# A change to a kernel

A Trainium2 kernel in raw Bass. Each change is traced through the code before it is run; then its result is given, and at the end why.

## The inputs

From the reference program:

~~~python
D_MODEL = 1024
BATCH = 1
SEQ = 256
DEPTH = 1
DEC_BATCH = 1
DEC_SEQ = 64
PAST_LEN = 512
CHUNK = 64
N_META = 16
N_HEADS = 8
N_KV = 2
Q_PER_KV = N_HEADS // N_KV
HEAD_DIM = 64
D_ATTN = N_HEADS * HEAD_DIM
D_KV = N_KV * HEAD_DIM
WINDOW = 128
WIN_CHUNKS = WINDOW // CHUNK
ROPE_DIM = HEAD_DIM // 4
ROPE_THETA = 500000.0
D_RNN = D_MODEL
N_RNN_BLOCKS = 8
RNN_BLOCK = D_RNN // N_RNN_BLOCKS
CONV_W = 4
LRU_C = 8.0
N_GROUPS = 4
EXPERTS_PER_GROUP = 4
N_EXPERTS = N_GROUPS * EXPERTS_PER_GROUP
TOP_K_INNER = 2
D_EXPERT = 512
ALPHA = (2 * DEPTH) ** 0.25
BETA = (8 * DEPTH) ** -0.25
LN_EPS = 1e-5
D_IN = D_ATTN + 2 * D_KV + 2 * D_RNN + 2 * D_MODEL
IN_SPLITS = (D_ATTN, D_ATTN + D_KV, D_ATTN + 2 * D_KV, D_ATTN + 2 * D_KV + D_RNN, D_ATTN + 2 * D_KV + 2 * D_RNN)
kernel_name = 'hybrid_swa_sink_rglru_hmoe_stream_step'
~~~

The reference program's inputs, by name, type and shape:

~~~text
x_prompt: float32 [1, 256, 1024]
x_sample: float32 [1, 64, 1024]
cache_meta_k: float32 [1, 1, 16, 2, 64]
cache_meta_v: float32 [1, 1, 16, 2, 64]
cache_win_k: float32 [1, 1, 128, 2, 64]
cache_win_v: float32 [1, 1, 128, 2, 64]
state_conv: float32 [1, 1, 3, 1024]
state_h: float32 [1, 1, 1024]
meta_tokens: float32 [16, 1024]
ln_in_g: float32 [1024]
ln_in_b: float32 [1024]
w_in: float32 [1, 1024, 4864]
b_gate: float32 [1, 2048]
attn_sinks: float32 [1, 8]
conv_w: float32 [1, 4, 1024]
conv_b: float32 [1, 1024]
w_rg_a: float32 [1, 8, 128, 128]
b_rg_a: float32 [1, 1024]
w_rg_x: float32 [1, 8, 128, 128]
b_rg_x: float32 [1, 1024]
lru_lambda: float32 [1, 1024]
w_branch_attn: float32 [1, 512, 1024]
w_branch_rnn: float32 [1, 1024, 1024]
w_out: float32 [1, 1024, 1024]
ln1_g: float32 [1, 1024]
ln1_b: float32 [1, 1024]
w_group: float32 [1, 1024, 4]
b_group: float32 [1, 4]
w_router: float32 [1, 1024, 4, 4]
b_router: float32 [1, 4, 4]
w_gate: float32 [1, 16, 1024, 512]
w_up: float32 [1, 16, 1024, 512]
w_down: float32 [1, 16, 512, 1024]
ln2_g: float32 [1, 1024]
ln2_b: float32 [1, 1024]
~~~

## The kernel

This version passes the check below. Parts that the changes do not touch are left out, as marked.

~~~python
from contextlib import ExitStack
import numpy as np
import concourse.bass as bass
from concourse import mybir
F32 = mybir.dt.float32
I32 = mybir.dt.int32
ALU = mybir.AluOpType
ACT = mybir.ActivationFunctionType
AX_X = mybir.AxisListType.X
P = 128
D = 1024
KD = D // P
SEQ, DEC, META = 256, 64, 16
NTOK = SEQ + DEC
NALL = NTOK + META
CHUNK, WIN = 64, 128
NH, NKV, HD = 8, 2, 64
# ... lines 18 to 21 left out
LRU_C = 8.0
# ... lines 23 to 28 left out
NE = NG * EPG
FE = 512
KF = FE // P
TILE_ROWS = (128, 128, DEC + META)
OUT_ROWS = (128, 128, DEC)
TP = META + SEQ
# ... lines 35 to 45 stand in the diff
NUNIT = 32
C_XR = QKV
C_GR = C_XR + D
C_GL = C_GR + D
def const_layout():
    cols, at = {}, 0
# ... lines 52 to 54 left out
        cols[name] = (at, at + n)
        at += n
    return cols, at
CC, NCONST = const_layout()
# ... lines 59 to 92 left out
NVEC = _at
class Ring:
    def __init__(self, banks, full, free, names):
        self.banks, self.full, self.free = banks, full, free
# ... lines 97 to 103 left out
    def claim(self, eng, name):
        _, free, n = self.sems(name)
        if n >= 1:
            eng.wait_ge(free, n)
        return self.bank(name)
    def arrived(self, eng, name):
        full, _, n = self.sems(name)
# ... lines 111 to 113 left out
        _, free, n = self.sems(name)
        eng.wait_ge(free, n + 1)
    def f_full(self, name):
        return self.sems(name)[0]
# ... lines 118 to 121 left out
        self.eng, self.sem, self.n = eng, sem, 0
# ... lines 123 to 128 left out
def wait_past(eng, sem, n):
    if not (isinstance(n, int) and n == 0):
        eng.wait_ge(sem, n)
# ... lines 132 to 136 left out
def chunk_blocks(c):
# ... lines 138 to 140 left out
    out, at, end = [], 0, off + hi - lo
    while at < end:
        out.append((at, min(P, end - at)))
        at += P
# ... lines 145 to 154 stand in the diff
        m += [("r", c), ("i", c)]
    gr = iter(range(KD))
# ... lines 157 to 161 left out
        for _ in range(GR_AFTER[c]):
            m.append(("gr", next(gr)))
    for mm in range(KD):
# ... lines 165 to 172 left out
def build(nc, t, outs):
    (y_prompt, y_sample, meta_k, meta_v, win_k, win_v, conv_p, h_p, new_k, new_v, conv_s, h_s) = outs
    with ExitStack() as ctx:
        def sb(name, shape, dt=F32):
            return ctx.enter_context(nc.sbuf_tensor(name, shape, dt))
        def sem(name):
            return ctx.enter_context(nc.semaphore(name))
        EXP = KD * FE + KD * FE + KF * D
        slots = sb("expert_slots", [P, 3 * EXP])
        NWORK = 3 * D + KD * (NALL + META) + 2 * KD * NTOK + 4 * NTOK + 160
        work = sb("work", [P, NWORK])
        const = sb("const", [P, NCONST])
# ... lines 185 to 191 stand in the diff
            def take(self, *dims):
                n = int(np.prod(dims))
                ap = self.t[:, self.at:self.at + n]
                self.at += n
                assert self.at <= self.end, (self.at, self.end)
                if len(dims) == 2:
                    ap = ap.rearrange("p (a b) -> p a b", b=dims[1])
                if len(dims) == 3:
                    ap = ap.rearrange("p (a b c) -> p a b c", b=dims[1], c=dims[2])
                return ap
        def cst(name):
            return const[:, CC[name][0]:CC[name][1]]
        ident, before, ones = cst("ident"), cst("before"), cst("ones")
# ... lines 205 to 222 left out
        w_gate = [slots[:, i * EXP:i * EXP + KD * FE].rearrange("p (k f) -> p k f", f=FE) for i in range(3)]
        w_up = [slots[:, i * EXP + KD * FE:i * EXP + 2 * KD * FE].rearrange("p (k f) -> p k f", f=FE)
                for i in range(3)]
        w_down = [slots[:, i * EXP + 2 * KD * FE:(i + 1) * EXP].rearrange("p (k f) -> p k f", f=D)
# ... lines 227 to 231 left out
        attnT = area.take(4, NTOK)
        merged = area.take(KD, NTOK)
        z1T = rnnT
# ... lines 235 to 243 stand in the diff
        yg = [[fin.take(D) for _ in range(2)] for _ in range(3)]
        sm = Area(small, 0, 900)
        vrow = sm.take(P)
# ... lines 247 to 255 left out
        sp4, nsp4 = sm.take(KD), sm.take(KD)
        sp_t = [sm.take(KD) for _ in range(6)]
# ... lines 258 to 274 left out
        count_e, ov, ov_end, base = (rt.take(NE) for _ in range(4))
        ov_cmp, ov_exp = rt.take(NOV, NE), rt.take(NOV)
        eps = cst("eps")
        def vc(name, i, n=1):
            return vcol[:, VEC[name][0] + i:VEC[name][0] + i + n]
        banks = [ctx.enter_context(nc.psum_tensor(f"bank{i}", [P, 512], F32)) for i in range(8)]
# ... lines 281 to 287 stand in the diff
        lam_ready, lam_exp, cols_ready = sem("lam_ready"), sem("lam_exp"), sem("cols_ready")
        x_in = [sem(f"x_in{j}") for j in range(3)]
        norm_in = sem("norm_in")
        vec_in = sem("vec_in")
# ... lines 292 to 320 left out
        zeroed, zero_out = sem("zeroed"), sem("zero_out")
        ctrl_done = sem("ctrl_done")
        rows_scaled2 = sem("rows_scaled2")
        g_in = [sem(f"gate_in{i}") for i in range(3)]
# ... lines 325 to 341 stand in the diff
            elif u < U_RG:
                M.arrived(eng, ("xr", 2 * (u - U_XR) + 1))
# ... lines 344 to 351 left out
        def unit_loaded(eng, u):
# ... lines 353 to 355 left out
            eng.wait_ge(unit_in[u % RING], n)
        block = ctx.enter_context(nc.Block())
        @block.sync
        def _(sp):
            w_in = t["w_in"][0].rearrange("(k p) n -> p k n", p=P)
# ... lines 361 to 366 stand in the diff
            def unit(u):
                if u >= RING:
                    unit_consumed(sp, u - RING)
                dst, done = ring[u % RING], unit_in[u % RING]
                wide = dst.rearrange("p (k n) -> p k n", n=256)
                if u == U_RG:
                    half = dst.rearrange("p (w n e) -> p w n e", w=2, e=P)
                    sp.dma_start(half[:, 0], t["w_rg_a"][0].rearrange("n c e -> c n e")).then_inc(done, 16)
                    sp.dma_start(half[:, 1], t["w_rg_x"][0].rearrange("n c e -> c n e")).then_inc(done, 16)
                elif u < U_MERGE:
                    col = 256 * u if u < U_RG else C_GR + 256 * (u - U_GR)
                    sp.dma_start(wide, w_in[:, :, col:col + 256]).then_inc(done, 16)
                elif u < U_OUT:
                    mp, kind = divmod(u - U_MERGE, 4)
                    cols = slice(256 * mp, 256 * mp + 256)
                    if kind < 2:
                        col = C_GL + D * kind + 256 * mp
                        sp.dma_start(wide, w_in[:, :, col:col + 256]).then_inc(done, 16)
                    elif kind == 2:
                        for g in range(NKV):
                            src = w_pa[256 * g:256 * g + 256, cols].rearrange("(c d) n -> d c n", d=HD)
                            sp.dma_start(wide[HD * g:HD * g + HD, 0:4], src).then_inc(done, 16)
                    else:
                        sp.dma_start(wide, w_pr[:, cols].rearrange("(k p) n -> p k n", p=P)).then_inc(done, 16)
# ... lines 391 to 407 stand in the diff
            M.emptied(sp, ("PV", CHUNKS - 1))
            sp.wait_ge(tail_staged, 1)
            sp.wait_ge(kv_out, 16 * 6)
# ... lines 411 to 416 left out
            for u in range(NUNIT - RING, NUNIT):
                unit_consumed(sp, u)
# ... lines 419 to 435 stand in the diff
            sp.wait_ge(out_done, 48)
            sp.wait_ge(kv_out, 96)
# ... lines 438 to 444 stand in the diff
                pool.dma_start(vrow[a:b, :], src.rearrange(spec, p=P)).then_inc(vec_in, 16)
            for name, key in (("conv_b", "conv_b"), ("b_a", "b_rg_a"), ("b_x", "b_rg_x"), ("lam", "lru_lambda"),
                              ("b_gate", "b_gate")):
                a, b = VEC[name]
                pool.dma_start(vrow[a:b, :], t[key][0].rearrange("(c p) -> c p", p=P)).then_inc(vec_in, 16)
            a, b = VEC["state_h"]
            pool.dma_start(vrow[a:b, :], t["state_h"][0, 0].rearrange("(c p) -> c p", p=P)).then_inc(vec_in, 16)
            for h in range(2):
                src = t["attn_sinks"][0].rearrange("(c h) -> h c", h=2)[h:h + 1, :].to_broadcast([HD, 4])
                pool.dma_start(sink[HD * h:HD * h + HD, :], src, allow_slow_non_contiguous=True).then_inc(sink_in, 16)
            flat = "r h d -> r (h d)"
            pool.dma_start(kW, t["cache_win_k"][0, 0].rearrange(flat)).then_inc(cache_in, 16)
            pool.dma_start(vW, t["cache_win_v"][0, 0].rearrange(flat)).then_inc(cache_in, 16)
            pool.dma_start(kS[DEC:DEC + META, :], t["cache_meta_k"][0, 0].rearrange(flat)).then_inc(cache_in, 16)
# ... lines 459 to 471 stand in the diff
            for j in range(3):
                n = TILE_ROWS[j]
# ... lines 474 to 500 left out
            def gather(i, s):
                nc.gpsimd.indirect_dma_start(
                    out=xg[s][0:CAP, :], out_offset=None, in_=z1_dram[:, :],
                    in_offset=bass.IndirectOffsetOnAxis(ap=index_i[0:CAP, i:i + 1], axis=0)).then_inc(xg_in[s], 16)
            pool.wait_ge(route_done, 1)
            for i in range(NE):
                if i >= 3:
# ... lines 508 to 524 stand in the diff
                        out=yg[j][k][0:OUT_ROWS[j], :], out_offset=None, in_=y_dram[:, :],
                        in_offset=bass.IndirectOffsetOnAxis(ap=slot_i[0:OUT_ROWS[j], k, j:j + 1], axis=0))\
                        .then_inc(yg_in[j], 16)
# ... lines 528 to 536 stand in the diff
                    for k in range(4):
                        kk = 4 * h + k
                        mm = nc.tensor.transpose(b[:, k * P:k * P + n], rows[0:n, j, kk * P:kk * P + P], ident[0:n, 0:n])
                    mm.then_inc(S.f_full((kind, j, h)), 1)
# ... lines 541 to 544 left out
            for j in range(3):
# ... lines 546 to 548 left out
                for u in range(3):
# ... lines 550 to 552 left out
                    b = M.claim(pe, ("qkv", j, u))
                    for k in range(KD):
# ... lines 555 to 560 stand in the diff
                b = M.claim(pe, name)
                o = (c % 2) * P
                n = rhs(0).shape[-1]
                for k in range(kk):
                    mm = nc.tensor.matmul(b[:, 0:n], w[:, k, o:o + P], rhs(k), start=(k == 0), stop=(k == kk - 1))
                mm.then_inc(M.f_full(name), 1)
# ... lines 567 to 692 left out
            for i in range(3):
                mm = nc.tensor.matmul(b[:, NE * 3:NE * 4], ones, e_sum[:, i, :], start=(i == 0), stop=(i == 2))
            mm.then_inc(S.f_full("ranks"), 1)
            pe.wait_ge(selected, 1)
            b = S.claim(pe, "index")
            for k in range(2):
                for j in range(3):
                    mm = nc.tensor.matmul(b[0:CAP, 0:NITEM], rank_hot[:, k, CAP * j:CAP * j + CAP], item_hot[:, k, NITEM * j:NITEM * j + NITEM],
                                          start=(k == 0 and j == 0), stop=(k == 1 and j == 2))
            mm.then_inc(S.f_full("index"), 1)
# ... lines 703 to 752 stand in the diff
            step = Steps(act, act_step)
            run = nc.scalar.activation
            def norm_rows_load(g, b):
                for i, name in enumerate((g, b)):
                    row = t[name] if len(t[name].shape) == 2 else t[name].rearrange("(o d) -> o d", o=1)
                    act.dma_start(gb[:, i, :], row.to_broadcast([P, D])).then_inc(norm_in, 16)
            def deviation(i, j, n):
                act.wait_ge(var_ready, 3 * i + j + 1)
                run(rstd[0:n, j:j + 1], mv[0:n, j, 1:2], ACT.Sqrt, bias=eps[0:n, :], scale=1.0).then_inc(std_ready, 1)
            norm_rows_load("ln_in_g", "ln_in_b")
            act.wait_ge(const_in, 16)
            for j in range(3):
                deviation(0, j, TILE_ROWS[j])
            for j in range(3):
                n = TILE_ROWS[j]
                for h in range(2):
                    b = S.arrived(act, ("zT", j, h)).rearrange("p (k n) -> p k n", n=P)
                    if j == 2:
                        nc.scalar.copy(zT[:, 4 * h:4 * h + 4, 0:META], b[:, :, DEC:DEC + META])
                    at = META + P * j
                    nc.scalar.copy(zT[:, 4 * h:4 * h + 4, at:at + n], b[:, :, 0:n]).then_inc(S.f_free(("zT", j, h)), 1)
            act.wait_ge(lam_ready, 1)
            run(sp_t[1], sp_t[0], ACT.Exp, scale=-1.0).then_inc(lam_exp, 1)
            for j in range(3):
                n = TILE_ROWS[j]
                for u in range(3):
                    b = M.arrived(act, ("qkv", j, u))
                    if u < NKV:
                        dst = qkv[0:n, j, 0:NH * HD].rearrange("p (c g d) -> p g c d", g=NKV, d=HD)[:, u]
                        src = b[0:n, 0:256].rearrange("p (c d) -> p c d", d=HD)
                    else:
                        dst, src = qkv[0:n, j, NH * HD:QKV], b[0:n, 0:256]
                    nc.scalar.copy(dst, src).then_inc(M.f_free(("qkv", j, u)), 1)
            for c in range(KD):
                b = M.arrived(act, ("xr", c))
                nc.scalar.copy(xpad[:, c, GAP:GAP + TP], b[:, 0:TP])
                nc.scalar.copy(xpad[:, c, TP + 2 * GAP:XPAD], b[:, TP:NALL]).then_inc(M.f_free(("xr", c)), 1)
            for j in range(3):
                n = OUT_ROWS[j]
                b = M.arrived(act, ("QT", j)).rearrange("p (c x q) -> p x c q", c=4, q=CHUNK)
                for x in range(n // CHUNK):
                    cp = nc.scalar.copy(qT[:, 2 * j + x, :].rearrange("p (c q) -> p c q", q=CHUNK), b[:, x])
                cp.then_inc(M.f_free(("QT", j)), 1)
            b = M.arrived(act, "KT")
            nc.scalar.copy(kT, b[:, 0:NALL]).then_inc(M.f_free("KT"), 1)
            b = M.arrived(act, "KS")
            nc.scalar.copy(kTs, b[:, 0:WIN + DEC + META]).then_inc(M.f_free("KS"), 1)
            act.wait_ge(cols_ready, 1)
# ... lines 801 to 863 left out
            turned(2)
# ... lines 865 to 893 stand in the diff
        def _(dve):
            step = Steps(dve, dve_step)
            V = nc.vector
            tt, stt, ts = V.tensor_tensor, V.scalar_tensor_tensor, V.tensor_scalar
            def alone(inst):
                step(inst)
                step.settle()
            def moments(j, n):
                for h in range(2):
                    step(V.bn_stats(stats[0:n, j, 6 * h:6 * h + 6], rows[0:n, j, 512 * h:512 * h + 512]))
                step.settle()
                V.bn_aggr(mv[0:n, j, :], stats[0:n, j, :]).then_inc(var_ready, 1)
            def normed(i, j, n):
                dve.wait_ge(std_ready, 3 * i + j + 1)
                alone(V.reciprocal(rstd[0:n, j:j + 1], rstd[0:n, j:j + 1]))
                dve.wait_ge(var_ready, 3 * i + j + 1)
                alone(ts(rows[0:n, j, :], rows[0:n, j, :], mv[0:n, j, 0:1], rstd[0:n, j:j + 1], ALU.subtract, ALU.mult))
                if j == 0:
# ... lines 912 to 922 stand in the diff
            alone(ts(sp_t[1], vc("lam", 0, KD), -1.0, None, ALU.mult))
            tt(sp_t[0], sp_t[1], vc("lam", 0, KD), ALU.max).then_inc(lam_ready, 1)
            step(ts(hba, vc("b_a", 0, KD), 0.5, None, ALU.mult))
            step(ts(hbx, vc("b_x", 0, KD), 0.5, None, ALU.mult))
            step(ts(hbg, vc("b_gate", 0, 2 * KD), 0.5, None, ALU.mult))
            step(V.memset(xpad[:, :, 0:GAP], 0.0))
            states = vc("state_conv", 0, GAP * KD).rearrange("p (j c) -> p c j", c=KD)
            step(V.tensor_copy(xpad[:, :, TP + GAP:TP + 2 * GAP], states))
            dve.wait_ge(lam_exp, 1)
            alone(ts(sp_t[2], sp_t[1], 2.0, None, ALU.add))
            alone(V.reciprocal(sp_t[2], sp_t[2]))
            alone(tt(sp_t[2], sp_t[2], sp_t[1], ALU.mult))
            alone(tt(sp_t[3], sp_t[2], sp_t[2], ALU.mult))
            alone(ts(sp_t[4], sp_t[3], 1.0 / 17, None, ALU.mult))
            for k in (15, 13, 11, 9, 7, 5, 3):
                alone(stt(sp_t[4], sp_t[4], 1.0 / k, sp_t[3], ALU.add, ALU.mult))
            alone(stt(sp_t[4], sp_t[4], 1.0, sp_t[2], ALU.add, ALU.mult))
            alone(ts(sp_t[5], vc("lam", 0, KD), -1.0, 0.0, ALU.mult, ALU.max))
            alone(stt(sp_t[5], sp_t[4], 2.0, sp_t[5], ALU.mult, ALU.add))
            alone(ts(sp4, sp_t[5], 0.5 * LRU_C, None, ALU.mult))
            ts(nsp4, sp_t[5], -0.5 * LRU_C, None, ALU.mult).then_inc(cols_ready, 1)
            rot = [gel[0][:, 80 * i:80 * i + 80].rearrange("p (h d) -> p h d", d=HALF) for i in range(4)]
            for j in range(3):
                n = TILE_ROWS[j]
                for u in range(3):
# ... lines 948 to 955 left out
                step(tt(x1, rot[0][0:n], rot[1][0:n], ALU.subtract))
                step.settle()
                tt(x2, rot[2][0:n], rot[3][0:n], ALU.add).then_inc(roped, 1)
                dve.wait_ge(roped, j + 1)
            for c in range(0, KD, 2):
                for q in (c, c + 1):
                    M.emptied(dve, ("xr", q))
                    step(ts(xc[:, q, :], xpad[:, q, 0:TW], vc("conv_w", q), vc("conv_b", q), ALU.mult, ALU.add))
# ... lines 964 to 1035 left out
                    .then_inc(rnn_made, 1)
            for k, at in ((0, TP), (1, XPAD - GAP)):
# ... lines 1038 to 1044 stand in the diff
                    b = M.arrived(dve, (proj, m))
                    stt(mtmp[m % 2][w], mtmp[m % 2][w], 1.0, b[:, 0:NTOK], ALU.add, ALU.mult)\
# ... lines 1047 to 1049 left out
                tt(merged[:, m, :], mtmp[m % 2][0], mtmp[m % 2][1], ALU.add).then_inc(merge_made, 1)
            b = S.arrived(dve, "tail")
            V.tensor_copy(stage_rows[0:64, :], b[0:64, 0:P]).then_inc(S.f_free("tail"), 1)
# ... lines 1053 to 1137 left out
            inst.then_inc(selected, 1)
            alone(tt(ov_cmp, bc(ov_end.unsqueeze(1), NOV, NE), bc(cst("iota_ov").unsqueeze(2), NOV, NE), ALU.is_le))
# ... lines 1140 to 1168 stand in the diff
                dve.wait_ge(yg_in[j], 32)
                for k in range(2):
# ... lines 1171 to 1194 left out
~~~

## The check

Each version is built for the chip and then run in the instruction-level simulator with its race detector on. The run must end, and the outputs must be finite and agree with the reference within bounds. A version can fail by a data race, a semaphore race, a deadlock, NaN or inf, wrong values, a read of memory that it has not written, or a refusal by the build. The simulator fills memory that was never written with NaN and refuses most reads of bytes that still belong to an earlier tile. The race detector takes semaphore waits and drains, with what follows from them, as order. Queue order serves between TensorE's matmuls and transposes, except in the row-tile case below; on another engine it does not order a compute instruction's write after an earlier compute instruction's read, whatever the distance. It also counts as data races, when nothing orders them, two engines on one PSUM bank and 32-partition quadrant, reads included; two matmuls from different row tiles of one tiling mode into one bank and quadrant; and two Pool instructions in which different Q7 cores both read or both write the same 16 partitions, the cores being counted from each operand's start partition. A wait on an engine's compute instruction covers its earlier compute instructions. Most reads of SBUF or PSUM bytes last written under another tensor's name are refused, padding included.

## Change 1, to the kernel above

~~~diff
--- before.py
+++ after.py
@@ -35,11 +35,13 @@
 GAP = CONVW - 1
 TW = TP + GAP + DEC
 XPAD = TW + GAP
-CAP = 80
+FIRST, REST = 64, 32
+CAP = FIRST + REST
 LEVELS = NTOK // CAP
-NOV = 2 * NTOK // (CAP + 1) if CAP else 0
-NOV = min(NOV, 8)
+NOV = 2 * NTOK // (CAP + 1)
 NITEM = NE + NOV
+W_COUNT, W_REST, W_BEFORE, W_TOTAL = NOV, NOV + 1, NOV + 1 + NE, NOV + 1 + 2 * NE
+NWORD = W_TOTAL + 1
 UNIT = KD * 256
 RING = 6
 U_QKV, U_XR, U_RG, U_GR, U_MERGE, U_OUT = 0, 3, 7, 8, 12, 28
@@ -145,10 +147,10 @@
     return out + [(end, META)]
 def pe_fills():
     m, s = [], []
-    s.append("vec")
     for j in range(3):
         s += [("zT", j, h) for h in range(2)]
         m += [("qkv", j, u) for u in range(3)]
+    s.append("vec")
     m += [("xr", c) for c in range(KD)]
     m += [("QT", j) for j in range(3)] + ["KT", "KS"]
     for c in range(KD):
@@ -185,7 +187,7 @@
         small = sb("small", [P, 900])
         index_i = sb("index_i", [P, NITEM], I32)
         slot_i = sb("slot_i", [P, 2, 3], I32)
-        ctrl_i = sb("ctrl_i", [P, NOV + 1], I32)
+        ctrl_i = sb("ctrl_i", [P, NWORD], I32)
         class Area:
             def __init__(self, tensor, base, end):
                 self.t, self.at, self.end = tensor, base, end
@@ -235,9 +237,9 @@
         ea = Area(work, 3 * D, NWORK)
         xg = [ea.take(D) for _ in range(3)]
         xT = [ea.take(KD, CAP) for _ in range(3)]
-        hT = [ea.take(KF, CAP) for _ in range(3)]
-        yo = [ea.take(D) for _ in range(3)]
-        htmp = [ea.take(CAP) for _ in range(KF)]
+        yo = [ea.take(512) for _ in range(3)]
+        th_a, hid_a, hT_a = ea.take(256), ea.take(256), ea.take(256)
+        th_b, hid_b, hT_b, yo_b = ea.take(P), ea.take(P), ea.take(P), ea.take(256)
         gb = sb("norm_rows", [P, 2, D])
         mtmp = [[gb[:, i, NTOK * w:NTOK * w + NTOK] for w in range(2)] for i in range(2)]
         fin = Area(slots, 0, 3 * EXP)
@@ -281,7 +283,7 @@
         names_m, names_s = pe_fills()
         M = Ring(banks[0:4], [sem(f"m_full{i}") for i in range(4)], [sem(f"m_free{i}") for i in range(4)], names_m)
         S = Ring(banks[4:8], [sem(f"s_full{i}") for i in range(4)], [sem(f"s_free{i}") for i in range(4)], names_s)
-        TB, HB, YB = banks[0:2], banks[2:4] + banks[6:8], banks[4:6]
+        TB, HB, TH, YB, BB = banks[0:2], banks[2:5], banks[5], banks[6], banks[7]
         z1_dram = nc.dram_tensor("z1_rows", [NTOK, D], F32, kind="Internal")
         y_dram = nc.dram_tensor("expert_rows", [NITEM * CAP, D], F32, kind="Internal")
         const_in = sem("const_in")
@@ -325,17 +327,24 @@
         u_in = [sem(f"up_in{i}") for i in range(3)]
         d_in = [sem(f"down_in{i}") for i in range(3)]
         xg_in = [sem(f"xg_in{i}") for i in range(3)]
-        xt_half = sem("xt_half")
-        hid_full = sem("hid_full")
-        hid_tanh = sem("hid_tanh")
-        hid_mul = sem("hid_mul")
-        hid_made = sem("hid_made")
-        y_full = sem("y_full")
-        y_made = sem("y_made")
+        xt_full, xt_made = sem("xt_full"), sem("xt_made")
+        ha_full, ha_tanh, ha_half, ha_made = [sem(f"ha_{n}") for n in ("full", "tanh", "half", "made")]
+        hta_full, hta_made = sem("hta_full"), sem("hta_made")
+        ya_full, ya_made = sem("ya_full"), sem("ya_made")
         y_out = [sem(f"y_out{i}") for i in range(3)]
-        xt_full = sem("xt_full")
+        hb_full, hb_tanh, hb_half, hb_made = [sem(f"hb_{n}") for n in ("full", "tanh", "half", "made")]
+        htb_full, htb_made = sem("htb_full"), sem("htb_made")
+        yb_full, yb_made, yb_out = sem("yb_full"), sem("yb_made"), sem("yb_out")
+        y_written = sem("y_written")
         yg_in = [sem(f"yg_in{j}") for j in range(3)]
         out_done = sem("out_done")
+        def word(eng, at, most):
+            return eng.value_load(ctrl_i[0:1, at:at + 1] if isinstance(at, int) else ctrl_i[0:1, bass.ds(at, 1)],
+                                  min_val=0, max_val=most)
+        def rest_words(eng, i):
+            return word(eng, i + W_REST, 1), word(eng, i + W_BEFORE, NE)
+        def overflow_words(eng):
+            return word(eng, W_COUNT, NOV), word(eng, W_TOTAL, NE)
         def unit_consumed(eng, u):
             if u < U_XR:
                 M.arrived(eng, ("qkv", 2, u))
@@ -361,6 +370,7 @@
             w_pa, w_pr, w_o = t["w_branch_attn"][0], t["w_branch_rnn"][0], t["w_out"][0]
             xp, xs = t["x_prompt"][0], t["x_sample"][0]
             sp.dma_start(rows[:, 0, :], xp[0:P, :]).then_inc(x_in[0], 16)
+            sp.dma_start(const[:], t["const"]).then_inc(const_in, 16)
             sp.dma_start(rows[:, 1, :], xp[P:2 * P, :]).then_inc(x_in[1], 16)
             sp.dma_start(rows[0:DEC, 2, :], xs).then_inc(x_in[2], 16)
             sp.dma_start(rows[DEC:DEC + META, 2, :], t["meta_tokens"]).then_inc(x_in[2], 16)
@@ -391,17 +401,17 @@
                 else:
                     c = 256 * (u - U_OUT)
                     sp.dma_start(wide, w_o[:, c:c + 256].rearrange("(k p) n -> p k n", p=P)).then_inc(done, 16)
+            def load_hidden(e, s):
+                src = (t["w_gate"][0, e:e + 1], t["w_up"][0, e:e + 1]) if isinstance(e, int) else \
+                    (t["w_gate"][0, bass.ds(e, 1)], t["w_up"][0, bass.ds(e, 1)])
+                sp.dma_start(w_gate[s], src[0].rearrange("o (k p) f -> p (o k) f", p=P)).then_inc(g_in[s], 16)
+                sp.dma_start(w_up[s], src[1].rearrange("o (k p) f -> p (o k) f", p=P)).then_inc(u_in[s], 16)
+            def load_down(e, s):
+                src = t["w_down"][0, e:e + 1] if isinstance(e, int) else t["w_down"][0, bass.ds(e, 1)]
+                sp.dma_start(w_down[s], src.rearrange("o (k p) f -> p (o k) f", p=P)).then_inc(d_in[s], 16)
             def expert(e, s):
-                sp.dma_start(w_gate[s], t["w_gate"][0, e].rearrange("(k p) f -> p k f", p=P)).then_inc(g_in[s], 16)
-                sp.dma_start(w_up[s], t["w_up"][0, e].rearrange("(k p) f -> p k f", p=P)).then_inc(u_in[s], 16)
-                sp.dma_start(w_down[s], t["w_down"][0, e].rearrange("(k p) f -> p k f", p=P)).then_inc(d_in[s], 16)
-            def expert_dyn(e, s):
-                sp.dma_start(w_gate[s], t["w_gate"][0, bass.ds(e, 1)].rearrange("o (k p) f -> p (o k) f", p=P))\
-                    .then_inc(g_in[s], 16)
-                sp.dma_start(w_up[s], t["w_up"][0, bass.ds(e, 1)].rearrange("o (k p) f -> p (o k) f", p=P))\
-                    .then_inc(u_in[s], 16)
-                sp.dma_start(w_down[s], t["w_down"][0, bass.ds(e, 1)].rearrange("o (k p) f -> p (o k) f", p=P))\
-                    .then_inc(d_in[s], 16)
+                load_hidden(e, s)
+                load_down(e, s)
             for u in range(U_MERGE + 8):
                 unit(u)
             sp.wait_ge(rnn_made, 4)
@@ -419,17 +429,22 @@
             expert(2, 2)
             with sp.Fori(1, NE // 3) as n:
                 for s in range(3):
-                    sp.wait_ge(y_full, 3 * n + (s - 2))
-                    expert_dyn(3 * n + s, s)
-            sp.wait_ge(y_full, NE - 3)
-            expert(NE - 1, 0)
+                    i = 3 * n + s
+                    sp.wait_ge(hta_full, i - 2)
+                    load_hidden(i, s)
+                    sp.wait_ge(ya_full, i - 2)
+                    load_down(i, s)
+            sp.wait_ge(hta_full, NE - 3)
+            load_hidden(NE - 1, 0)
+            sp.wait_ge(ya_full, NE - 3)
+            load_down(NE - 1, 0)
             sp.wait_ge(ctrl_done, 1)
-            count = sp.value_load(ctrl_i[0:1, NOV:NOV + 1], min_val=0, max_val=NOV)
+            count = sp.value_load(ctrl_i[0:1, W_COUNT:W_COUNT + 1], min_val=0, max_val=NOV)
             with sp.If(count > 0):
                 with sp.Fori(0, count) as v:
-                    sp.wait_ge(y_full, v + NE)
+                    sp.wait_ge(ya_full, v + NE)
                     e = sp.value_load(ctrl_i[0:1, bass.ds(v, 1)], min_val=0, max_val=NE - 1)
-                    expert_dyn(e, 1)
+                    expert(e, 1)
             for j, dst in enumerate((y_prompt[0, 0:P, :], y_prompt[0, P:SEQ, :], y_sample[0])):
                 sp.wait_ge(rows_ready, 7 + j)
                 sp.dma_start(dst, rows[0:OUT_ROWS[j], j, :]).then_inc(out_done, 16)
@@ -438,7 +453,6 @@
             sp.wait_ge(tail_out, 64)
         @block.gpsimd
         def _(pool):
-            pool.dma_start(const[:], t["const"]).then_inc(const_in, 16)
             for name, key, spec in (("conv_w", "conv_w", "j (c p) -> (j c) p"), ("state_conv", "state_conv", "j (c p) -> (j c) p")):
                 a, b = VEC[name]
                 src = t[key][0] if name == "conv_w" else t[key][0, 0]
@@ -459,13 +473,12 @@
             pool.dma_start(vS[DEC:DEC + META, :], t["cache_meta_v"][0, 0].rearrange(flat)).then_inc(cache_in, 16)
             nc.gpsimd.memset(merged[:, 0:4, :].rearrange("p k n -> p (k n)")[:, 0:D], 0.0).then_inc(zeroed, 1)
             pool.wait_ge(zeroed, 1)
-            left = NOV * CAP
-            while left:
-                n = min(left, 112)
-                at = NITEM * CAP - left
-                pool.dma_start(y_dram[at:at + n, :], merged[0:n, 0:4, :].rearrange("p k n -> p (k n)")[:, 0:D])\
-                    .then_inc(zero_out, 16)
-                left -= n
+            zeros = merged[0:REST, 0:4, :].rearrange("p k n -> p (k n)")[:, 0:D]
+            for i in range(NE):
+                pool.dma_start(y_dram[CAP * i + FIRST:CAP * (i + 1), :], zeros).then_inc(zero_out, 16)
+            zeros = merged[0:CAP, 0:4, :].rearrange("p k n -> p (k n)")[:, 0:D]
+            for i in range(NE, NITEM):
+                pool.dma_start(y_dram[CAP * i:CAP * (i + 1), :], zeros).then_inc(zero_out, 16)
             for j in range(3):
                 for h in range(2):
                     S.emptied(pool, ("zT", j, h))
@@ -508,17 +521,12 @@
                     pool.wait_ge(xt_full, i - 2)
                 gather(i, i % 3)
             pool.wait_ge(ctrl_done, 1)
-            count = pool.value_load(ctrl_i[0:1, NOV:NOV + 1], min_val=0, max_val=NOV)
+            count = pool.value_load(ctrl_i[0:1, W_COUNT:W_COUNT + 1], min_val=0, max_val=NOV)
             for v in range(NOV):
                 with pool.If(count > v):
                     pool.wait_ge(xt_full, NE + v)
                     gather(NE + v, 1)
-            pool.wait_ge(zero_out, 16 * -(-NOV * CAP // 112))
-            for s in range(3):
-                pool.wait_ge(y_out[s], 16 * len(range(s, NE, 3)))
-            for v in range(NOV):
-                with pool.If(count > v):
-                    pool.wait_ge(y_out[1], 16 * (len(range(1, NE, 3)) + v + 1))
+            pool.wait_ge(y_written, 1)
             for j in range(3):
                 for k in range(2):
                     nc.gpsimd.indirect_dma_start(
@@ -528,9 +536,6 @@
         @block.tensor
         def _(pe):
             pe.wait_ge(const_in, 16)
-            pe.wait_ge(vec_in, 128)
-            b = S.claim(pe, "vec")
-            nc.tensor.transpose(b[:, 0:NVEC], vrow[0:NVEC, :], ident[0:NVEC, 0:NVEC]).then_inc(S.f_full("vec"), 1)
             def transpose_rows(kind, j, n):
                 for h in range(2):
                     b = S.claim(pe, (kind, j, h))
@@ -555,6 +560,9 @@
                         mm = nc.tensor.matmul(b[0:n, 0:256], zT[:, k, META + P * j:META + P * j + n], w[:, k, :],
                                               start=(k == 0), stop=(k == KD - 1))
                     mm.then_inc(M.f_full(("qkv", j, u)), 1)
+            pe.wait_ge(vec_in, 128)
+            b = S.claim(pe, "vec")
+            nc.tensor.transpose(b[:, 0:NVEC], vrow[0:NVEC, :], ident[0:NVEC, 0:NVEC]).then_inc(S.f_full("vec"), 1)
             def chan(u, c, name, rhs, kk):
                 unit_loaded(pe, u)
                 w = ring[u % RING].rearrange("p (k n) -> p k n", n=256)
@@ -703,50 +711,76 @@
             pe.wait_ge(route_done, 1)
             def turn(i, s, n):
                 pe.wait_ge(xg_in[s], 16 * (n + 1))
-                wait_past(pe, xt_half, 2 * i)
+                wait_past(pe, xt_made, i)
                 for h in range(2):
                     for k in range(4):
                         mm = nc.tensor.transpose(TB[h][:, k * CAP:k * CAP + CAP], xg[s][0:CAP, P * (4 * h + k):P * (4 * h + k) + P],
                                                  ident[0:CAP, 0:CAP])
                 mm.then_inc(xt_full, 1)
+            def tiles(bank, cols, lhsT, rhs, kk, m):
+                for k in range(kk):
+                    for j in range(P // m):
+                        mm = nc.tensor.matmul(bank[m * j:m * j + m, cols], lhsT(k), rhs(k, j), start=(k == 0), stop=(k == kk - 1))
+                return mm
             def hidden(i, s, n):
-                pe.wait_ge(xt_half, 2 * (i + 1))
+                pe.wait_ge(xt_made, i + 1)
                 pe.wait_ge(g_in[s], 16 * (n + 1))
+                tiles(HB[s], slice(0, 256), lambda k: xT[s][:, k, 0:FIRST],
+                      lambda k, j: w_gate[s][:, k, 256 * j:256 * j + 256], KD, FIRST)
                 pe.wait_ge(u_in[s], 16 * (n + 1))
-                wait_past(pe, hid_made, KF * i)
-                for m in range(KF):
-                    for q, w in enumerate((w_gate[s], w_up[s])):
-                        for k in range(KD):
-                            mm = nc.tensor.matmul(HB[m][:, CAP * q:CAP * q + CAP], w[:, k, P * m:P * m + P], xT[s][:, k, :],
-                                                  start=(k == 0), stop=(k == KD - 1))
-                    mm.then_inc(hid_full, 1)
+                tiles(HB[s], slice(256, 512), lambda k: xT[s][:, k, 0:FIRST],
+                      lambda k, j: w_up[s][:, k, 256 * j:256 * j + 256], KD, FIRST).then_inc(ha_full, 1)
             def down(i, s, n):
                 pe.wait_ge(d_in[s], 16 * (n + 1))
-                wait_past(pe, y_made, 2 * i)
-                for k in range(KF):
-                    pe.wait_ge(hid_made, KF * i + k + 1)
-                    for h in range(2):
-                        mm = nc.tensor.matmul(YB[h][0:CAP, :], hT[s][:, k, :], w_down[s][:, k, 512 * h:512 * h + 512],
-                                              start=(k == 0), stop=(k == KF - 1))
-                mm.then_inc(y_full, 1)
-            turn(0, 0, 0)
-            def round_of(n):
+                pe.wait_ge(hta_made, i + 1)
+                wait_past(pe, ya_made, i)
+                tiles(YB, slice(0, 512), lambda k: hT_a[:, P * (k % 2) + FIRST * (k // 2):P * (k % 2) + FIRST * (k // 2) + FIRST],
+                      lambda k, j: w_down[s][:, k, 512 * j:512 * j + 512], KF, FIRST).then_inc(ya_full, 1)
+            def turn_hidden(i):
+                pe.wait_ge(ha_made, i + 1)
+                for h in range(2):
+                    mm = nc.tensor.transpose(TH[:, P * h:P * h + P], hid_a[:, P * h:P * h + P], ident)
+                mm.then_inc(hta_full, 1)
+            def rest(s, n, b):
+                tiles(BB, slice(0, P), lambda k: xT[s][:, k, FIRST:CAP], lambda k, j: w_gate[s][:, k, P * j:P * j + P], KD, REST)
+                tiles(BB, slice(P, 2 * P), lambda k: xT[s][:, k, FIRST:CAP], lambda k, j: w_up[s][:, k, P * j:P * j + P], KD, REST)\
+                    .then_inc(hb_full, 1)
+                pe.wait_ge(hb_made, b + 1)
+                nc.tensor.transpose(BB[:, 2 * P:3 * P], hid_b, ident).then_inc(htb_full, 1)
+                pe.wait_ge(d_in[s], 16 * (n + 1))
+                pe.wait_ge(htb_made, b + 1)
+                tiles(BB, slice(0, 256), lambda k: hT_b[:, REST * k:REST * k + REST],
+                      lambda k, j: w_down[s][:, k, 256 * j:256 * j + 256], KF, REST).then_inc(yb_full, 1)
+            def maybe_rest(i, s, n):
+                has, b = rest_words(pe, i)
+                with pe.If(has > 0):
+                    rest(s, n, b)
+            pe.wait_ge(ctrl_done, 1)
+            def round_of(n, first):
                 for s in range(3):
                     i = 3 * n + s
                     hidden(i, s, n)
+                    if not (first and s == 0):
+                        down(i - 1, (s - 1) % 3, n if s else n - 1)
                     turn(i + 1, (s + 1) % 3, n + (s + 1) // 3)
-                    down(i, s, n)
-            round_of(0)
+                    maybe_rest(i, s, n)
+                    turn_hidden(i)
+            turn(0, 0, 0)
+            round_of(0, True)
             with pe.Fori(1, NE // 3) as n:
-                round_of(n)
+                round_of(n, False)
             hidden(NE - 1, 0, NE // 3)
+            down(NE - 2, 2, NE // 3 - 1)
+            maybe_rest(NE - 1, 0, NE // 3)
+            turn_hidden(NE - 1)
             down(NE - 1, 0, NE // 3)
-            pe.wait_ge(ctrl_done, 1)
-            count = pe.value_load(ctrl_i[0:1, NOV:NOV + 1], min_val=0, max_val=NOV)
+            count, total = overflow_words(pe)
             with pe.If(count > 0):
                 with pe.Fori(0, count) as v:
                     turn(v + NE, 1, v + NE // 3)
                     hidden(v + NE, 1, v + NE // 3)
+                    rest(1, v + NE // 3, total + v)
+                    turn_hidden(v + NE)
                     down(v + NE, 1, v + NE // 3)
         @block.scalar
         def _(act):
@@ -865,29 +899,61 @@
             norm_rows_load("ln2_g", "ln2_b")
             act.wait_ge(lg_exp_in, 1)
             run(exo, exi, ACT.Exp).then_inc(lg_exp, 1)
-            def item(i, s, n):
-                for m in range(KF):
-                    act.wait_ge(hid_full, KF * i + (m + 1))
-                    run(htmp[m], HB[m][:, 0:CAP], ACT.Tanh, scale=0.5).then_inc(hid_tanh, 1)
-                act.wait_ge(y_full, i + 1)
-                wait_past(act, y_out[s], 16 * n)
-                for h in range(2):
-                    nc.scalar.copy(yo[s][0:CAP, 512 * h:512 * h + 512], YB[h][0:CAP, :]).then_inc(y_made, 1)
-                act.wait_ge(y_made, 2 * i + 2)
-                dst = y_dram[i * CAP:(i + 1) * CAP, :] if isinstance(i, int) else y_dram[bass.ds(i * CAP, CAP), :]
-                act.dma_start(dst, yo[s][0:CAP, :]).then_inc(y_out[s], 16)
+            def gate_tanh(i, s):
+                act.wait_ge(ha_full, i + 1)
+                run(th_a, HB[s][:, 0:256], ACT.Tanh, scale=0.5).then_inc(ha_tanh, 1)
+            def rows_out(i, s, n):
+                act.wait_ge(ya_full, i + 1)
+                wait_past(act, y_out[s], 32 * n)
+                nc.scalar.copy(yo[s], YB[:, :]).then_inc(ya_made, 1)
+                act.wait_ge(ya_made, i + 1)
+                for h in range(2):
+                    cols = slice(512 * h, 512 * h + 512)
+                    dst = y_dram[i * CAP:i * CAP + FIRST, cols] if isinstance(i, int) else \
+                        y_dram[bass.ds(i * CAP, FIRST), cols]
+                    act.dma_start(dst, yo[s][FIRST * h:FIRST * h + FIRST, :]).then_inc(y_out[s], 16)
+            def rest(i, b):
+                act.wait_ge(hb_full, b + 1)
+                run(th_b, BB[:, 0:P], ACT.Tanh, scale=0.5).then_inc(hb_tanh, 1)
+                act.wait_ge(yb_full, b + 1)
+                nc.scalar.copy(yo_b, BB[:, 0:256]).then_inc(yb_made, 1)
+                act.wait_ge(yb_made, b + 1)
+                for j in range(4):
+                    cols = slice(256 * j, 256 * j + 256)
+                    dst = y_dram[i * CAP + FIRST:(i + 1) * CAP, cols] if isinstance(i, int) else \
+                        y_dram[bass.ds(i * CAP + FIRST, REST), cols]
+                    act.dma_start(dst, yo_b[REST * j:REST * j + REST, :]).then_inc(yb_out, 16)
+                act.wait_ge(yb_out, 64 * b + 64)
+            def maybe_rest(i):
+                has, b = rest_words(act, i)
+                with act.If(has > 0):
+                    rest(i, b)
             act.wait_ge(route_done, 1)
-            for s in range(3):
-                item(s, s, 0)
+            def round_of(n, first):
+                for s in range(3):
+                    i = 3 * n + s
+                    gate_tanh(i, s)
+                    if not (first and s == 0):
+                        rows_out(i - 1, (s - 1) % 3, n if s else n - 1)
+                    maybe_rest(i)
+            round_of(0, True)
             with act.Fori(1, NE // 3) as n:
-                for s in range(3):
-                    item(3 * n + s, s, n)
-            item(NE - 1, 0, NE // 3)
-            act.wait_ge(ctrl_done, 1)
-            count = act.value_load(ctrl_i[0:1, NOV:NOV + 1], min_val=0, max_val=NOV)
+                round_of(n, False)
+            gate_tanh(NE - 1, 0)
+            rows_out(NE - 2, 2, NE // 3 - 1)
+            maybe_rest(NE - 1)
+            rows_out(NE - 1, 0, NE // 3)
+            count, total = overflow_words(act)
             with act.If(count > 0):
                 with act.Fori(0, count) as v:
-                    item(v + NE, 1, v + NE // 3)
+                    gate_tanh(v + NE, 1)
+                    rest(v + NE, total + v)
+                    rows_out(v + NE, 1, v + NE // 3)
+            act.wait_ge(y_out[0], 32 * (NE // 3 + 1))
+            act.wait_ge(y_out[2], 32 * (NE // 3))
+            act.wait_ge(y_out[1], 32 * (count + NE // 3))
+            act.wait_ge(zero_out, 16 * NITEM)
+            nc.scalar.copy(th_a[:, 0:1], ident[:, 0:1]).then_inc(y_written, 1)
             for j in range(3):
                 deviation(2, j, OUT_ROWS[j])
         @block.vector
@@ -912,11 +978,12 @@
                     dve.wait_ge(norm_in, 32 * (i + 1))
                 alone(tt(rows[0:n, j, :], rows[0:n, j, :], gb[0:n, 0, :], ALU.mult))
                 tt(rows[0:n, j, :], rows[0:n, j, :], gb[0:n, 1, :], ALU.add).then_inc(rows_ready, 1)
-            for j in range(3):
-                dve.wait_ge(x_in[j], 16 if j < 2 else 32)
-                moments(j, TILE_ROWS[j])
-            for j in range(3):
-                normed(0, j, TILE_ROWS[j])
+            for j in range(4):
+                if j < 3:
+                    dve.wait_ge(x_in[j], 16 if j < 2 else 32)
+                    moments(j, TILE_ROWS[j])
+                if j > 0:
+                    normed(0, j - 1, TILE_ROWS[j - 1])
             b = S.arrived(dve, "vec")
             V.tensor_copy(vcol, b[:, 0:NVEC]).then_inc(S.f_free("vec"), 1)
             S.emptied(dve, "vec")
@@ -1038,7 +1105,7 @@
                 V.tensor_copy(stage[:, 24 * k:24 * k + 24].rearrange("p (j c) -> p c j", c=KD), xpad[:, :, at:at + GAP])
             V.tensor_copy(stage[:, 48:56], gate_i[:, :, TP - 1])
             V.tensor_copy(stage[:, 56:64], gate_i[:, :, TW - 1]).then_inc(tail_staged, 1)
-            dve.wait_ge(zero_out, 16 * -(-NOV * CAP // 112))
+            dve.wait_ge(zero_out, 16 * NITEM)
             for m in range(KD):
                 for w, (gate, proj) in enumerate((("ga", "pa"), ("gr_gate", "pr"))):
                     M.emptied(dve, (gate, m))
@@ -1140,29 +1207,59 @@
             alone(V.tensor_reduce(ov_exp, ov_cmp, AX_X, ALU.add))
             alone(ts(ov_exp, ov_exp, float(NE - 1), None, ALU.min))
             step(V.tensor_copy(ctrl_i[:, 0:NOV], ov_exp))
-            V.tensor_copy(ctrl_i[:, NOV:NOV + 1], ov_end[:, NE - 1:NE]).then_inc(ctrl_done, 1)
+            step(V.tensor_copy(ctrl_i[:, W_COUNT:W_REST], ov_end[:, NE - 1:NE]))
+            alone(ts(ov, count_e, float(FIRST), None, ALU.is_gt))
+            alone(V.tensor_tensor_scan(ov_end, ones[:, 0:NE], ov, 0.0, ALU.mult, ALU.add))
+            step(V.tensor_copy(ctrl_i[:, W_REST:W_BEFORE], ov))
+            step(V.tensor_copy(ctrl_i[:, W_TOTAL:NWORD], ov_end[:, NE - 1:NE]))
+            tt(ctrl_i[:, W_BEFORE:W_TOTAL], ov_end, ov, ALU.subtract).then_inc(ctrl_done, 1)
             dve.wait_ge(ctrl_done, 1)
             b = S.arrived(dve, "index")
             V.tensor_copy(index_i[0:CAP, :], b[0:CAP, 0:NITEM]).then_inc(route_done, 1)
             dve.wait_ge(route_done, 1)
-            def item(i, s):
+            def columns(i, s):
                 dve.wait_ge(xt_full, i + 1)
                 for h in range(2):
-                    V.tensor_copy(xT[s][:, 4 * h:4 * h + 4, :], TB[h][:, 0:4 * CAP].rearrange("p (k c) -> p k c", c=CAP))\
-                        .then_inc(xt_half, 1)
-                for m in range(KF):
-                    dve.wait_ge(hid_tanh, KF * i + (m + 1))
-                    stt(htmp[m], htmp[m], 1.0, HB[m][:, 0:CAP], ALU.add, ALU.mult).then_inc(hid_mul, 1)
-                    dve.wait_ge(hid_mul, KF * i + (m + 1))
-                    stt(hT[s][:, m, :], htmp[m], 0.5, HB[m][:, CAP:2 * CAP], ALU.mult, ALU.mult).then_inc(hid_made, 1)
+                    cp = V.tensor_copy(xT[s][:, 4 * h:4 * h + 4, :], TB[h][:, 0:4 * CAP].rearrange("p (k c) -> p k c", c=CAP))
+                cp.then_inc(xt_made, 1)
+            def silu(i, th, out, gate, up, tanh, half, made):
+                dve.wait_ge(tanh, i + 1)
+                stt(th, th, 1.0, gate, ALU.add, ALU.mult).then_inc(half, 1)
+                dve.wait_ge(half, i + 1)
+                stt(out, th, 0.5, up, ALU.mult, ALU.mult).then_inc(made, 1)
+            def silu_first(i, s):
+                silu(i, th_a, hid_a, HB[s][:, 0:256], HB[s][:, 256:512], ha_tanh, ha_half, ha_made)
+            def hidden_columns(i):
+                dve.wait_ge(hta_full, i + 1)
+                V.tensor_copy(hT_a, TH[:, 0:256]).then_inc(hta_made, 1)
+            def rest(b):
+                silu(b, th_b, hid_b, BB[:, 0:P], BB[:, P:2 * P], hb_tanh, hb_half, hb_made)
+                dve.wait_ge(htb_full, b + 1)
+                V.tensor_copy(hT_b, BB[:, 2 * P:3 * P]).then_inc(htb_made, 1)
+            def maybe_rest(i):
+                has, b = rest_words(dve, i)
+                with dve.If(has > 0):
+                    rest(b)
+            columns(0, 0)
+            def round_of(n):
+                for s in range(3):
+                    i = 3 * n + s
+                    silu_first(i, s)
+                    columns(i + 1, (s + 1) % 3)
+                    maybe_rest(i)
+                    hidden_columns(i)
             with dve.Fori(0, NE // 3) as n:
-                for s in range(3):
-                    item(3 * n + s, s)
-            item(NE - 1, 0)
-            count = dve.value_load(ctrl_i[0:1, NOV:NOV + 1], min_val=0, max_val=NOV)
+                round_of(n)
+            silu_first(NE - 1, 0)
+            maybe_rest(NE - 1)
+            hidden_columns(NE - 1)
+            count, total = overflow_words(dve)
             with dve.If(count > 0):
                 with dve.Fori(0, count) as v:
-                    item(v + NE, 1)
+                    columns(v + NE, 1)
+                    silu_first(v + NE, 1)
+                    rest(total + v)
+                    hidden_columns(v + NE)
             dve.wait_ge(rows_scaled2, 3)
             for j in range(3):
                 n = OUT_ROWS[j]
~~~

### Trace

1. The diff, hunk by hunk:
   - Constants: CAP 80→96 (FIRST 64 + REST 32), NOV 640//97 = 6, NITEM 22, and word offsets for `ctrl_i`.
   - `pe_fills`: "vec" moves from the head of list s to after the six zT fills.
   - `ctrl_i` widens to NWORD.
   - Work areas: new yo, th_a, hid_a, hT_a, th_b, hid_b, hT_b, yo_b.
   - PSUM: HB = banks 2-4, TH = 5, YB = 6, BB = 7.
   - Semaphores: ha_*, hta_*, ya_*, hb_*, htb_*, yb_*, y_written, and register word helpers.
   - SP: the const load moves here; expert loads split into hidden and down; the waits become hta_full and ya_full.
   - Pool: 22 zero DMAs, and one y_written wait replaces the y_out waits.
   - PE: the "vec" transpose moves from before all transposes to after the qkv loop; the expert pipeline is new.
   - ACT: new expert pipeline and y_written.
   - DVE: LN moments and normed are interleaved; zero_out wait is 16*NITEM; new control words; new expert pipeline.

2. Constants and zeroing. Zero DMAs are 16 + 6 = 22 = NITEM, so `16 * NITEM` is the full count. DVE waits for it before the merge, and ACT's y_dram writes follow route_done, so zero rows precede rest rows. An expert count of 320 needs thresholds 96, 192, 288, which is LEVELS = 3. The consumers of LEVELS and the const layout are left out.

3. Const load on SP. `sp.dma_start(const[:], ...)` still raises const_in by 16, its only increment printed. PE and ACT wait 16. Closed by `pe.wait_ge(const_in, 16)`.

4. DVE's interleaved LN. j=0: moments(0). j=1: moments(1), normed(0). j=3: normed(2). `normed` waits std_ready j+1. ACT's deviation(0, j) waits var_ready j+1, raised by moments(j), already issued. The change makes no cycle there.

5. The move of "vec". Does any engine need vec before PE can reach its new place?
   - PE now runs the loop `for j in range(3)`, with `b = M.claim(pe, ("qkv", j, u))` for u = 0..2, and only after the loop `pe.wait_ge(vec_in, 128)`, `S.claim(pe, "vec")` and the transpose.
   - The dedented position after `mm.then_inc(M.f_full(("qkv", j, u)), 1)` puts it after all nine qkv fills.
   - M has `banks[0:4]`, and its list begins with the nine qkv names. The first four claims, (0,0), (0,1), (0,2), (1,0), find n = 0. The fifth, (1,1), has n = 1 on bank 0: `if n >= 1: eng.wait_ge(free, n)`. The index arithmetic in `sems` is left out, but nine fills in four banks need a free whatever the rotation.

6. Who frees a qkv bank? ACT: `nc.scalar.copy(dst, src).then_inc(M.f_free(("qkv", j, u)), 1)`. ACT's program is: three deviations; six zT copies; `act.wait_ge(lam_ready, 1)`; Exp; and only then the qkv copies. None of this is in the diff, so the lam_ready wait still stands in front of every qkv copy.

7. Who raises lam_ready? DVE: `tt(sp_t[0], sp_t[1], vc("lam", 0, KD), ALU.max).then_inc(lam_ready, 1)`, placed after `b = S.arrived(dve, "vec")`. That needs the full increment on PE's "vec" transpose. No other printed line raises lam_ready or fills "vec".

8. The cycle in numbers:
   - PE waits at qkv (1,1) for m_free0 ≥ 1.
   - ACT waits for lam_ready ≥ 1, at 0.
   - DVE waits for the S full count of "vec", whose transpose lies behind PE's nine qkv fills.
   - In the old code the transpose was PE's first instruction after vec_in, so DVE could raise lam_ready without any qkv free.

9. Could another path break it? Suppose ACT reaches its wait late: it still needs lam_ready before any qkv copy. ScalarE's queue is strict FIFO, as the Trainium skill's PSUM page states, and the wait sits in ACT's instruction stream. Left-out lines 541-552 belong to the PE loop; they could hold x or zT waits, but the diff shows the vec transpose only after the loop. The cycle stands.

10. Before the cycle, is there a race? PE's zT transposes claim S banks; the fifth needs a zT free from ACT, which comes before lam_ready. These proceed. Pool's zero DMAs read merged after `pool.wait_ge(zeroed, 1)`. Nothing printed races.

11. Expert pipeline, briefly. `tiles` uses K = 128, with outputs at partitions 0/64 or 0/32/64/96: column tiles in separate quadrants, so each start flag clears only its own. Gate and up share HB[s] in turn; ACT reads after ha_full. TH reuse: down(i) waits hta_made i+1 before turn_hidden(i+1). y_out totals 32*6, 32*5, 32*(5+count) match 6, 5 and 5+count items.

12. Is BB reuse ordered? PE's rest(i+1) writes BB columns 0:128 while ACT's rest(i) may still do `nc.scalar.copy(yo_b, BB[:, 0:256])`. PE's waits on ACT and DVE between the two are ha_made i+1, xt_made i+2, hta_made i+1 and ya_made i. ACT raises ya_made to i in rows_out(i-1), before rest(i); DVE raises the others without waiting for yb_made. No printed PE wait names yb_made. Two adjacent experts above 64 rows, or two overflow items, would expose a bank race. It depends on the draw and lies after routing.

13. Ranking. The cycle PE → ACT → DVE → PE occurs in the projection phase on every schedule and for every input. The BB race lies far later and needs particular counts. The forecast is a hang: PE stops at the fifth qkv claim, ACT at lam_ready, DVE at "vec".

Verdict before the run: it deadlocks (chance of passing: 2 in 100).

### Result

The version deadlocked.

~~~text
DeadlockException: Deadlock detected!
simulate(): machine quiescent with 64 timeline(s) still parked — deadlock:
  core 0 I-291: parked on SemWait { wait: SyncWait { sync_type: semaphore, id: 104, ant_name: Some("m_free0"), wait_mode: sem_ge_imm, wait_value: Some(3), wait_reg: None }, receive_overhead_ns: 8 }
  core 0 I-2934: parked on SemWait { wait: SyncWait { sync_type: semaphore, id: 117, ant_name: Some("lam_ready"), wait_mode: sem_ge_imm, wait_value: Some(1), wait_reg: None }, receive_overhead_ns: 8 }
  core 0 I-3856: parked on SemWait { wait: SyncWait { sync_type: semaphore, id: 110, ant_name: Some("s_full2"), wait_mode: sem_ge_imm, wait_value: Some(2), wait_reg: None }, receive_overhead_ns: 7 }
[cut]
~~~

## Trying a fix

Steps 5 to 8 found it: `lam_ready` ≥ 1 is ACT's wait, `s_full2` ≥ 2 DVE's for "vec"; the `m_free0` ≥ 3 line is likely a left-out wait, and the message is cut. ACT must copy qkv before `lam_ready`. Step 12's missing `yb_made` wait is added too.

~~~diff
--- before.py
+++ after.py
@@ -752,4 +752,5 @@
                 tiles(BB, slice(0, 256), lambda k: hT_b[:, REST * k:REST * k + REST],
                       lambda k, j: w_down[s][:, k, 256 * j:256 * j + 256], KF, REST).then_inc(yb_full, 1)
+                pe.wait_ge(yb_made, b + 1)
             def maybe_rest(i, s, n):
                 has, b = rest_words(pe, i)
@@ -806,6 +807,4 @@
                     at = META + P * j
                     nc.scalar.copy(zT[:, 4 * h:4 * h + 4, at:at + n], b[:, :, 0:n]).then_inc(S.f_free(("zT", j, h)), 1)
-            act.wait_ge(lam_ready, 1)
-            run(sp_t[1], sp_t[0], ACT.Exp, scale=-1.0).then_inc(lam_exp, 1)
             for j in range(3):
                 n = TILE_ROWS[j]
@@ -818,4 +817,6 @@
                         dst, src = qkv[0:n, j, NH * HD:QKV], b[0:n, 0:256]
                     nc.scalar.copy(dst, src).then_inc(M.f_free(("qkv", j, u)), 1)
+            act.wait_ge(lam_ready, 1)
+            run(sp_t[1], sp_t[0], ACT.Exp, scale=-1.0).then_inc(lam_exp, 1)
             for c in range(KD):
                 b = M.arrived(act, ("xr", c))
~~~

ACT now frees all nine qkv banks without DVE, so PE reaches "vec", DVE raises `lam_ready`, and ACT's Exp answers before the xr copies. The late "vec" stays. The wait on `yb_made` orders each BB refill after ACT's copy, and ACT needs nothing later from PE to reach it. The main risk is a second fault in left-out lines, such as a size that depends on CAP or a wait that the early "vec" used to imply. Chance of passing: 77 in 100.

The patched version passed the check.

The run confirms that the ring is gone; it was not run on a chip. The `lam_ready` move cures the deadlock. "ACT must copy qkv before `lam_ready`" holds only while "vec" stands behind a qkv claim that needs a freed bank, the fifth or a later one. "All nine qkv banks" is wrong: there are nine qkv fills in four banks. The reading of `m_free0` rests on a left-out line. The `yb_made` wait, at the end of PE's `rest`, was not tested alone and gives up PE's overlap with ACT's BB copy; a wait before the next BB fill would suffice.

## Why change 1 failed

The rule comes from the code: a wait whose only increment lies behind itself, here through two other engines, never ends. In the kernel before change 1 PE issued the "vec" transpose before its first qkv claim, and that protected the same ACT order. For BB the check's own rule applies: a bank is not refilled while another engine may still read it. A chip would hang on the ring too; not run.

The trace in hindsight. The forecast was right. Steps 5 to 8 decided it, and the rotation they left open fits round-robin banks. Step 6's "six zT copies" is false: there are six zT fills but eight copies, since j == 2 adds one per half. Step 9 puts lines 541 to 544 in the PE loop, but they stand before it; the cycle is the same.

The finding in step 12 holds in the code: before the patch no PE wait ordered rest(i+1) after ACT's copy from BB. The last expert, if it has more than 64 rows, followed by the first overflow item is a further such pair. The patched version orders them all, but its pass does not show whether adjacent rest items occurred. Steps 2 and 9 note left-out lines but do not decide anything by them.

To carry over. When a transpose or other fill is moved behind claims that need a ring bank to be freed first, follow the engine that frees those banks and check that none of its earlier waits depends, through a third engine, on the moved fill.
